# Ordering of the tensor engine's expert phase after the routing and gate tables

A Trainium2 kernel in raw Bass, reviewed for correctness before it was run.

## The reference

~~~python
import jax
import jax.numpy as jnp
from jax import lax
import numpy as np
D_MODEL = 2048
BATCH = 1
SEQ = 512
DEPTH = 1
GRID_W = 64
CTX_LEN = 256
D_POOL = 1024
POOL_WINDOWS = (2, 4, 8, 16)
N_POOL_GROUPS = 4
POOL_GROUP = D_POOL // N_POOL_GROUPS
HG_HEADS = 8
HG_DK = 128
HG_DV = 128
HG_WIDTH = HG_HEADS * HG_DK
CHUNK = 64
N_BRANCH = 2
IN_COLS = D_POOL + 5 * HG_WIDTH + N_BRANCH * D_MODEL
N_EXPERTS = 16
N_EXPERT_GROUPS = 4
EXPERTS_PER_GROUP = N_EXPERTS // N_EXPERT_GROUPS
TOP_K = 2
D_EXPERT = 512
MOE_BLOCK = 128
EPS = 1e-6
kernel_name = 'hybrid_pool_hgrn2_moe_dit'
def rmsnorm(x, w):
    x32 = x.astype(jnp.float32)
    y = x32 * lax.rsqrt(jnp.mean(x32 * x32, axis=-1, keepdims=True) + EPS)
    return (y * w.astype(jnp.float32)).astype(x.dtype)
def window_mean(u, w):
    L = u.shape[2]
    u32 = u.astype(jnp.float32)
    cs = jnp.concatenate([jnp.zeros_like(u32[:, :, :1]), jnp.cumsum(u32, axis=2)], axis=2)
    t = jnp.arange(L)
    lo = jnp.maximum(t - w // 2, 0)
    hi = jnp.minimum(t + w // 2 - 1, L - 1)
    s = jnp.take(cs, hi + 1, axis=2) - jnp.take(cs, lo, axis=2)
    cnt = (hi - lo + 1).astype(jnp.float32)
    return (s / cnt[:, None]).astype(u.dtype)
def pool_mixer(u, w_pg, pool_scale):
    outs = []
    for g, w in enumerate(POOL_WINDOWS):
        ug = u[..., g * POOL_GROUP:(g + 1) * POOL_GROUP]
        outs.append(jnp.einsum('brlc,cd->brld', window_mean(ug, w) - ug, w_pg[g]))
    return jnp.concatenate(outs, axis=-1) * pool_scale
def heads(a):
    b, t = a.shape[:2]
    return a.reshape(b, t, HG_HEADS, -1).transpose(0, 2, 1, 3).astype(jnp.float32)
def hgrn2_inputs(zq, zf_fwd, zf_bwd, zi, lb_fwd, lb_bwd):
    q = heads(jax.nn.silu(zq.astype(jnp.float32)))
    v = heads(zi)
    def gate(zf, lb):
        f = lb + (1.0 - lb) * jax.nn.sigmoid(zf.astype(jnp.float32))
        return heads(1.0 - f), heads(jnp.log(f))
    k_f, lf_f = gate(zf_fwd, lb_fwd)
    k_b, lf_b = gate(zf_bwd, lb_bwd)
    stack = lambda a, b: jnp.stack([a, jnp.flip(b, axis=2)])
    return stack(q, q), stack(k_f, k_b), stack(lf_f, lf_b), stack(v, v)
def hgrn2_scan(q, k, log_f, v, s0):
    T = q.shape[3]
    n = T // CHUNK
    def to_chunks(a):
        return jnp.moveaxis(a.reshape(a.shape[:3] + (n, CHUNK, a.shape[-1])), 3, 0)
    lower = jnp.tril(jnp.ones((CHUNK, CHUNK), dtype=bool))
    def step(S, inp):
        qc, kc, lfc, vc = inp
        b = jnp.cumsum(lfc, axis=-2)
        diff = b[..., :, None, :] - b[..., None, :, :]
        dec = jnp.exp(jnp.where(lower[:, :, None], diff, -jnp.inf))
        attn = jnp.einsum('dbhtk,dbhtsk,dbhsk->dbhts', qc, dec, kc)
        o = (jnp.einsum('dbhtk,dbhkv->dbhtv', qc * jnp.exp(b), S)
             + jnp.einsum('dbhts,dbhsv->dbhtv', attn, vc))
        bl = b[..., -1:, :]
        S = (jnp.exp(bl[..., 0, :])[..., None] * S
             + jnp.einsum('dbhsk,dbhsv->dbhkv', kc * jnp.exp(bl - b), vc))
        return S, o
    sT, o = lax.scan(step, s0, (to_chunks(q), to_chunks(k), to_chunks(log_f), to_chunks(v)))
    o = jnp.moveaxis(o, 0, 3).reshape(v.shape)
    return o, sT
def hgrn2_readout(o2, og, w_norm):
    o = o2[0] + jnp.flip(o2[1], axis=2)
    o = o * lax.rsqrt(jnp.mean(o * o, axis=-1, keepdims=True) + EPS)
    b, _, t, _ = o.shape
    o = o.transpose(0, 2, 1, 3).reshape(b, t, HG_WIDTH)
    return (o * w_norm.astype(jnp.float32) * jax.nn.silu(og.astype(jnp.float32))).astype(og.dtype)
def split_in(z):
    cuts = [D_POOL + j * HG_WIDTH for j in range(6)] + [D_POOL + 5 * HG_WIDTH + D_MODEL]
    return jnp.split(z, cuts, axis=-1)
def branch_merge(p, o2, og, gp, gh, grid, w_pg, pool_scale, hg_norm_w, w_bp, w_bh, w_out):
    b, t, _ = p.shape
    pool = pool_mixer(p.reshape((b,) + grid + (D_POOL,)), w_pg, pool_scale).reshape(b, t, D_POOL)
    hg = hgrn2_readout(o2, og, hg_norm_w)
    m = jax.nn.sigmoid(gp) * (pool @ w_bp) + jax.nn.sigmoid(gh) * (hg @ w_bh)
    return m @ w_out
def token_mixers(hl, hc, w_in, w_pg, pool_scale, hg_norm_w, lb_fwd, lb_bwd, w_bp, w_bh, w_out, need_ctx):
    b, n, _ = hl.shape
    rows = n // GRID_W
    pl, ql, ffl, fbl, il, ogl, gpl, ghl = split_in(hl @ w_in)
    pc, qc, ffc, fbc, ic, ogc, gpc, ghc = split_in(hc @ w_in)
    s0 = jnp.zeros((2, b, HG_HEADS, HG_DK, HG_DV), jnp.float32)
    o_ctx, s_ctx = hgrn2_scan(*hgrn2_inputs(qc, ffc, fbc, ic, lb_fwd, lb_bwd), s0)
    o_lat, _ = hgrn2_scan(*hgrn2_inputs(ql, ffl, fbl, il, lb_fwd, lb_bwd), s_ctx)
    yl = branch_merge(pl, o_lat, ogl, gpl, ghl, (rows, GRID_W), w_pg, pool_scale, hg_norm_w, w_bp, w_bh, w_out)
    if not need_ctx:
        return yl, None
    yc = branch_merge(pc, o_ctx, ogc, gpc, ghc, (1, hc.shape[1]), w_pg, pool_scale, hg_norm_w, w_bp, w_bh, w_out)
    return yl, yc
def moe_ffn(h, w_router, router_bias, w1, w3, w2):
    T, D = h.shape
    scores = jax.nn.sigmoid(h.astype(jnp.float32) @ w_router.astype(jnp.float32))
    sel = scores + router_bias.astype(jnp.float32)
    grp = sel.reshape(T, N_EXPERT_GROUPS, EXPERTS_PER_GROUP)
    grp_score = lax.top_k(grp, 2)[0].sum(-1)
    g_idx = jnp.argmax(grp_score, axis=-1)
    in_grp = jnp.take_along_axis(grp, g_idx[:, None, None], axis=1)[:, 0]
    _, loc = lax.top_k(in_grp, TOP_K)
    e_idx = (g_idx[:, None] * EXPERTS_PER_GROUP + loc).astype(jnp.int32)
    gate = jnp.take_along_axis(scores, e_idx, axis=1)
    gate = gate / jnp.sum(gate, axis=-1, keepdims=True)
    n_assign = T * TOP_K
    flat_e = e_idx.reshape(-1)
    flat_tok = jnp.repeat(jnp.arange(T, dtype=jnp.int32), TOP_K)
    order = jnp.argsort(flat_e)
    se, stok, sgate = flat_e[order], flat_tok[order], gate.reshape(-1)[order]
    counts = jnp.bincount(flat_e, length=N_EXPERTS)
    starts = jnp.cumsum(counts) - counts
    pcounts = (counts + MOE_BLOCK - 1) // MOE_BLOCK * MOE_BLOCK
    pends = jnp.cumsum(pcounts)
    dest = (pends - pcounts)[se] + jnp.arange(n_assign) - starts[se]
    n_blocks = -(-n_assign // MOE_BLOCK) + N_EXPERTS
    buf_tok = jnp.zeros((n_blocks * MOE_BLOCK,), jnp.int32).at[dest].set(stok)
    blk_e = jnp.minimum(jnp.searchsorted(pends, jnp.arange(n_blocks) * MOE_BLOCK, side='right'), N_EXPERTS - 1)
    xb = h[buf_tok].reshape(n_blocks, MOE_BLOCK, D)
    def expert_block(args):
        xblk, e = args
        return (jax.nn.silu(xblk @ w1[e]) * (xblk @ w3[e])) @ w2[e]
    yb = lax.map(expert_block, (xb, blk_e)).reshape(n_blocks * MOE_BLOCK, D)
    return jnp.zeros_like(h).at[stok].add(yb[dest] * sgate[:, None].astype(h.dtype))
def setup_inputs(seed: int = 0) -> dict:
    key = jax.random.key(seed)
    ks = jax.random.split(key, 22)
    D = D_MODEL
    nrm = lambda k, shape, s: jax.random.normal(k, shape, jnp.float32) * s
    return {
        'x': nrm(ks[0], (BATCH, SEQ, D), 1.0),
        'c': nrm(ks[1], (BATCH, D), 1.0),
        'ctx': nrm(ks[2], (BATCH, CTX_LEN, D), 1.0),
        'c_ctx': nrm(ks[3], (D,), 1.0),
        'w_ada': nrm(ks[4], (DEPTH, D, 6 * D), 0.5 * D ** -0.5),
        'b_ada': nrm(ks[5], (DEPTH, 6 * D), 0.01),
        'norm1_w': 1.0 + nrm(ks[6], (DEPTH, D), 0.02),
        'norm2_w': 1.0 + nrm(ks[7], (DEPTH, D), 0.02),
        'w_in': nrm(ks[8], (DEPTH, D, IN_COLS), D ** -0.5),
        'w_pool_group': nrm(ks[9], (DEPTH, N_POOL_GROUPS, POOL_GROUP, POOL_GROUP), POOL_GROUP ** -0.5),
        'pool_scale': 1.0 + nrm(ks[10], (DEPTH, D_POOL), 0.02),
        'hg_norm_w': 1.0 + nrm(ks[11], (DEPTH, HG_WIDTH), 0.02),
        'lb_logits': nrm(ks[12], (2, DEPTH, HG_WIDTH), 0.1),
        'w_branch_pool': nrm(ks[13], (DEPTH, D_POOL, D), D_POOL ** -0.5),
        'w_branch_hgrn': nrm(ks[14], (DEPTH, HG_WIDTH, D), HG_WIDTH ** -0.5),
        'w_out': nrm(ks[15], (DEPTH, D, D), D ** -0.5),
        'w_router': nrm(ks[16], (D, N_EXPERTS), D ** -0.5),
        'router_bias': nrm(ks[17], (N_EXPERTS,), 0.01),
        'w_e1': nrm(ks[18], (DEPTH, N_EXPERTS, D, D_EXPERT), D ** -0.5),
        'w_e3': nrm(ks[19], (DEPTH, N_EXPERTS, D, D_EXPERT), D ** -0.5),
        'w_e2': nrm(ks[20], (DEPTH, N_EXPERTS, D_EXPERT, D), D_EXPERT ** -0.5),
        'final_norm_w': 1.0 + nrm(ks[21], (D,), 0.02),
    }
def reference(x, c, ctx, c_ctx, w_ada, b_ada, norm1_w, norm2_w, w_in, w_pool_group, pool_scale,
              hg_norm_w, lb_logits, w_branch_pool, w_branch_hgrn, w_out, w_router, router_bias,
              w_e1, w_e3, w_e2, final_norm_w):
    b, n, d = x.shape
    sc = jax.nn.silu(c)
    scc = jax.nn.silu(c_ctx)
    lbw = jax.nn.softmax(lb_logits.astype(jnp.float32), axis=1)
    lb = jnp.cumsum(lbw, axis=1) - lbw[:, :1]
    xl, xc = x, ctx
    for i in range(DEPTH):
        last = i == DEPTH - 1
        mod_l = jnp.split((sc @ w_ada[i] + b_ada[i])[:, None, :], 6, axis=-1)
        mod_c = jnp.split(scc @ w_ada[i] + b_ada[i], 6, axis=-1)
        hl = rmsnorm(xl, norm1_w[i]) * (1 + mod_l[1]) + mod_l[0]
        hc = rmsnorm(xc, norm1_w[i]) * (1 + mod_c[1]) + mod_c[0]
        yl, yc = token_mixers(hl, hc, w_in[i], w_pool_group[i], pool_scale[i], hg_norm_w[i],
                              lb[0, i], lb[1, i], w_branch_pool[i], w_branch_hgrn[i], w_out[i], not last)
        xl = xl + mod_l[2] * yl
        hl2 = rmsnorm(xl, norm2_w[i]) * (1 + mod_l[4]) + mod_l[3]
        if last:
            f = moe_ffn(hl2.reshape(-1, d), w_router, router_bias, w_e1[i], w_e3[i], w_e2[i])
            xl = xl + mod_l[5] * f.reshape(xl.shape)
        else:
            xc = xc + mod_c[2] * yc
            hc2 = rmsnorm(xc, norm2_w[i]) * (1 + mod_c[4]) + mod_c[3]
            tokens = jnp.concatenate([hl2.reshape(-1, d), hc2.reshape(-1, d)], axis=0)
            f = moe_ffn(tokens, w_router, router_bias, w_e1[i], w_e3[i], w_e2[i])
            xl = xl + mod_l[5] * f[:b * n].reshape(xl.shape)
            xc = xc + mod_c[5] * f[b * n:].reshape(xc.shape)
    return rmsnorm(xl, final_norm_w)
_drawn_inputs = setup_inputs
def setup_inputs(seed=0):
    import zlib
    import numpy as np
    out = dict(_drawn_inputs(seed))
    spreads = {}
    factors = {'ctx': 8.0,
     'c_ctx': 7.549,
     'b_ada': 3.031,
     'norm1_w': 3.857,
     'norm2_w': 2.689,
     'pool_scale': 7.662,
     'hg_norm_w': 4.297,
     'final_norm_w': 2.759}
    for name, (base, spread) in spreads.items():
        noise = np.random.default_rng([zlib.crc32(name.encode()), seed]).standard_normal(out[name].shape)
        drawn = base * np.exp(spread * noise) if base else spread * noise
        out[name] = jnp.asarray(drawn.astype(out[name].dtype))
    for name, factor in factors.items():
        out[name] = (out[name] * factor).astype(out[name].dtype)
    return out
~~~

## The kernel before

This version failed with a data race:

~~~text
PsumBankConflict: PSUM bank conflict (core 0): PE WRITE(ps) and the earlier DVE READ(ps) both use PSUM bank 2, partitions 0-31, and nothing orders them: the earlier instruction is DVE instruction #1390 and engine PE is only synchronized with DVE instructions through #1385. Two engines may not access one 2048-byte PSUM bank within the same 32-partition quadrant at the same time, reads included and whether or not their bytes overlap (here partitions 0-127 on DVE and 0-127 on PE): the bank is one single-ported RAM per partition and the hardware does not arbitrate. On trn2 the NEFF runs to completion and NRT reports TRAINIUM_NC_ERROR_TYPE_PSUM_COLLISION (NRT_EXEC_COMPLETED_WITH_ERR, code 1004), a colliding read can return corrupted data and a colliding Activation or DVE write is mostly dropped; measured for every pairing of a PE write, an Activation read or write and a DVE read or write in one block, clean across quadrants and across banks. Order the two with a semaphore wait, or put them on different banks. (neuron-cc's scheduler fences such pairs, in a pass concourse does not run; Tile serializes the accesses to each PSUM bank.)
Prior Instruction I-9065 : DVE TensorCopy wait:S[gate_mm]>=2 out=[dt.float32@gate_tab_154_set:[[24, 128], [1, 24]]] in=[dt.float32@ps_set+1024:[[4096, 128], [1, 24]]]  update:S[table_rdy]++1
[cut]
~~~

Parts that the change does not touch are left out, as marked.

~~~python
from contextlib import ExitStack
import numpy as np
import concourse.bass as bass
from concourse import mybir
F32 = mybir.dt.float32
F32R = mybir.dt.float32r
I32 = mybir.dt.int32
U8 = mybir.dt.uint8
ALU = mybir.AluOpType
ACT = mybir.ActivationFunctionType
AX = mybir.AxisListType
ds = bass.ds
P = 128
D = 2048
KT = D // P
SEQ = 512
CTX = 256
NTOK = SEQ // P
NCTX = CTX // P
HEADS = 8
D_POOL = 1024
WINDOWS = (2, 4, 8, 16)
GRID_W = 64
ROWS = SEQ // GRID_W
HALO = 8
PADW = GRID_W + 2 * HALO
LEVELS = 7
NCH = SEQ // P
CTX_LEVELS = 8
E = 16
GROUPS = 4
DX = 512
BLK = 128
NXTRA = 7
NBLK = E + NXTRA
EPS = 1e-6
UNIT = 1024
SLOTS = 6
EH = 6
EP = 6
KB = 1024
BIG = 1 << 20
COL = dict(p=0, q=1024, ff=2048, fb=3072, i=4096, og=5120, gp=6144, gh=8192)
# ... lines 44 to 86 left out
def build(nc, x, c, ctx_tokens, c_ctx, w_ada, b_ada, norm1_w, norm2_w, w_in, w_pool_group, pool_scale,
# ... lines 88 to 102 left out
    mod_d = nc.dram_tensor("mod_rows", [1, 4 * D], F32).ap()
    m_d = nc.dram_tensor("merged", [KT, P, SEQ], F32).ap()
    h2_d = nc.dram_tensor("h2_rows", [SEQ, D], F32).ap()
    y_d = nc.dram_tensor("block_outputs", [NBLK * BLK, D], F32).ap()
    stack = ExitStack()
    with stack:
        base = (nc.sbuf_base + 63) // 64 * 64
        top = (nc.sbuf_usable_end - base) / KB
        def sem(name):
            return stack.enter_context(nc.semaphore(name))
        def psum(name, shape):
            return stack.enter_context(nc.psum_tensor(name, shape, F32))
# ... lines 115 to 169 left out
        QF = [QF_pair[:, 1, :], QF_pair[:, 0, :]]
        KG = [KG_pair[:, 0, :], KG_pair[:, 1, :]]
        TT = [ra.new("T_f", [P, SEQ], F32), ra.new("T_b", [P, SEQ], F32)]
        A = ra.new("A", [P, NCH, P], F32)
        k_mix = ra.new("k_mix", [P, SEQ], F32)
        S = [rb.new("S_f", [P, NCH, P], F32), rb.new("S_b", [P, NCH, P], F32)]
# ... lines 176 to 273 left out
        T_AT = [0] + [sum(SEQ >> k for k in range(1, l)) for l in range(1, LEVELS + 1)]
# ... lines 275 to 287 left out
        ZA, ZB, BF, BB, BD, TR, OB, UB = range(8)
# ... lines 289 to 337 left out
        M_BASE = [32] * 3 + [128] * 4 + [0]
# ... lines 339 to 344 left out
        LG_PART, LG_MM, LG_RDY, LG_SCORE = 1, 2, 3, 4
        COL_M4, COL_M3, COL_SUM, COL_GROUPS, COL_ZERO, COL_EXACT = 1, 2, 3, 4, 5, 6
        x2_T, X2_T, x2T_rdy, X2T = x_T, NTOK + NCTX, xT_act, 2 * (NTOK + NCTX)
        sel_rdy, pos_mm, onehot_rdy, tab_mm, table_rdy = (sem(s) for s in (
            "sel_rdy", "pos_mm", "onehot_rdy", "tab_mm", "table_rdy"))
        e_in = raw_in
        gate_mm, y0_in = sem("gate_mm"), [sem(f"y0_in{i}") for i in range(2)]
# ... lines 352 to 360 left out
        CTX_PIECES, H_PIECES, M_PIECES = 8, 16, 24
        ADA_HALF = KT // 2
        XT_H2 = 2 * (NTOK + NCTX)
        C_U, H_U = 6, 12
        U_H = HEADS * C_U
        U_M = U_H + HEADS * H_U
        S_W = U_M + KT * 6
        C_TILES = ("ff", "fb", "i")
        EARLY = HEADS // 2
        N_EARLY = 3 * EARLY
        C_STATE = (18, 22, 25, 29, 32, 38, 44, U_H + 1)
# ... lines 372 to 381 left out
        H_TILES = ("ff", "fb", "q", "i", "og", "p")
        def split_value(s):
            return SLOTS + s + 1
        E_BASE = [16 * (U_M // SLOTS + KT + 8)] * 4 + [16 * (U_M // SLOTS + KT)] * 2
        @block.sync
        def _(sp):
# ... lines 388 to 506 left out
            for n in range(8, 12):
                load_e(E * 12 - 12 + n, n % EP, piece(E - 1, n))
            sp.wait_ge(table_rdy, 1)
            n_extra = sp.value_load(route_i[0:1, 7:8], min_val=0, max_val=NXTRA)
            with sp.Fori(0, NXTRA) as b:
# ... lines 512 to 521 left out
        def _(pe):
# ... lines 523 to 689 left out
                            pe.wait_ge(ks_rdy, h + 1)
                            if lag:
                                pe.wait_ge(lv_sel, h * 8)
                            level(h, 0)
                            pe.wait_ge(f_rdy, h + 1)
                            pe.wait_ge(fb_rdy, h + 1)
                            level(h, 1)
                        if 7 <= u <= 11:
                            level(h, u - 5)
                        if u == 9:
                            pe.wait_ge(v_ev, h + 1)
                            if lag:
                                pe.wait_ge(kgT_rdy[0], h)
                            for t in range(NCH):
                                last = pe.transpose(ps[:, TR, t * P:(t + 1) * P], vT_sb[:, t * P:(t + 1) * P],
                                                    ident[:])
                            last.then_inc(v_T, 1)
                    if lag:
                        if u == 0:
                            level(hd, 7)
                        if u == 1:
                            pe.wait_ge(v_rdy, hd + 1)
                            turn_kg(0, hd)
                            pe.wait_ge(lv_sel, hd * 8 + 7)
                            turn_kg(1, hd)
                        if u == 2:
                            pe.wait_ge(hg_rdy, hd + 1)
                            chunk_sums(0, hd)
                            chunk_sums(1, hd)
                        if u == 3:
                            outputs(hd)
                        if u == 7:
                            pe.wait_ge(osq_rdy, hd + 1)
                            mm(bank(UB), ones[:], osq[:], start=True, stop=True).then_inc(n_mm, 1)
            lat_scan(0, True, False)
            with pe.Fori(1, HEADS) as h:
                lat_scan(h, True, True)
            lat_scan(HEADS, False, True)
            pe.wait_ge(pool_rdy, HEADS)
            pe.wait_ge(consts_in, 96)
            pe.wait_ge(lv_sel, HEADS * 8)
            pe.wait_ge(gate_rdy, HEADS)
            pe.wait_ge(p_ev, HEADS)
            for t in range(HEADS):
                g, half = t // 2, t % 2
                if t >= 4:
                    pe.wait_ge(pg_ev, t - 3)
                for k in range(2):
                    last = mm(bank((BF, BB, BD, TR)[t % 4]), w_pg[:, g, k, half * P:(half + 1) * P],
                              delta[:, 2 * g + k, :], start=(k == 0), stop=(k == 1))
                last.then_inc(pg_mm, 1)
            def branches(j):
                pe.wait_ge(m_rdy, j + 1)
                for u, a_hi, a_lo, b, p_sem, p_count in ((4, hg_hi, hg_lo, BF, h_split, H_PIECES + 7),
                                                         (5, poolT_hi, poolT_lo, BB, h_split, H_PIECES + 8)):
                    pe.wait_ge(p_sem, p_count)
                    pe.wait_ge(split_done, j * 6 + (SLOTS + U_M + u + 1))
                    for k in range(8):
                        hi, lo = (w[:, u % 2, k * P:(k + 1) * P] for w in (w_hi, w_lo))
                        mm(bank(b), hi, a_hi[:, k, :], start=(k == 0), stop=False)
                        mm(bank(b), hi, a_lo[:, k, :], start=False, stop=False)
                        last = mm(bank(b), lo, a_hi[:, k, :], start=False, stop=(k == 7))
                    last.then_inc(units_done, 1)
            def ada_sum(j):
                pe.wait_ge(ada2_free, j * 4 + 6)
                pe.wait_ge(row_rdy, j + 1)
                mm(ps[0:1, UB, :], ones[:, 0:1], acc[:], start=True, stop=True).then_inc(row_mm, 1)
            pe.wait_ge(pg_ev, HEADS)
            with pe.Fori(0, KT - 1) as j:
                branches(j)
                for u in range(4):
                    if u % 2 == 0:
                        pe.wait_ge((gh_rdy, gp_rdy)[u // 2], j + 2)
                    unit(j * 6 + (U_M + 6 + u), u % 2, u % 2, hl_hi, hl_lo, bank((ZA, ZB)[u // 2]))
                ada_sum(j)
            branches(KT - 1)
            def turn_x2(cb, t):
                pe.wait_ge(x2_rdy, cb * 4 + (4 + t + 1))
                n = cb * 4 + t
                if n == 9:
                    pe.wait_ge(m3_step, 2)
                if n >= 2:
                    pe.wait_ge(x2T_rdy, X2T + n - 1)
                for j in range(4):
                    last = pe.transpose(ps[:, 4 + t % 2, j * P:(j + 1) * P],
                                        x2[:, t, cb * 512 + j * P:cb * 512 + (j + 1) * P], ident[:])
                last.then_inc(x2_T, 1)
            def part_logits(cb):
                pe.wait_ge(x2T_rdy, X2T + cb * 4 + 4)
                pe.wait_ge(ws_rdy, cb + 1)
                for j in range(4):
                    last = mm(ps[32 * j:32 * j + 32, 6, :], w_scaled[:, j, :], x2T[:, j, :], start=(cb == 0),
                              stop=(cb == 3), tile_position=(0, 32 * j))
                last.then_inc(part_mm, 1)
            def project(cb):
                for u in range(8):
                    s = cb * 8 + (S_W + u)
                    pe.wait_ge(split_done, split_value(s))
                    pe.wait_ge(h_split, M_PIECES + u + 1)
                    for t in range(NTOK):
                        if u == 0:
                            pe.wait_ge(w_ev, cb * 4 + (t + 1))
                        if cb == 0 and u == 0 and t == 2:
                            pe.wait_ge(ph_rdy, KT + 1)
                        if cb == 0 and u == 0 and t == 3:
                            pe.wait_ge(m_rdy, KT + 1)
                        for kk in range(2):
                            k = 2 * u + kk
                            hi, lo = (w[:, u % 2, kk * 512:(kk + 1) * 512] for w in (w_hi, w_lo))
                            a_hi, a_lo = (m[:, k, t * P:(t + 1) * P] for m in (m_hi, m_lo))
                            mm(bank(t), a_hi, hi, start=(k == 0), stop=False)
                            mm(bank(t), a_hi, lo, start=False, stop=False)
                            last = mm(bank(t), a_lo, hi, start=False, stop=(k == KT - 1))
                        if u == 7 and t < NTOK - 1:
                            last.then_inc(w_mm, 1)
                    last.then_inc(units_done, 1)
                    if cb and u in (1, 2):
                        turn_x2(cb - 1, 2 * u - 2)
                        turn_x2(cb - 1, 2 * u - 1)
                    if cb and u == 4:
                        part_logits(cb - 1)
            project(0)
            ada_sum(KT - 1)
            project(1)
            project(2)
            pe.wait_ge(col_rdy, COL_SUM)
            pe.wait_ge(x2T_rdy, X2T + 8)
            mm(bank(TR, E), ones[:], m3_part[:], start=True, stop=True).then_inc(m3_step, 1)
            project(3)
            for t in range(NTOK):
                turn_x2(3, t)
            part_logits(3)
            pe.wait_ge(lg_step, LG_PART)
            pe.wait_ge(col_rdy, COL_GROUPS)
            pe.wait_ge(w_ev, 20)
            for t in range(NTOK):
                last = mm(ps[:, 0, t * E:(t + 1) * E], osq[:, t * P:(t + 1) * P], group_sum[:], start=True, stop=True)
            last.then_inc(lg_step, 1)
            pe.wait_ge(col_rdy, COL_EXACT)
            def keep_busy(n):
                for _ in range(n):
                    mm(bank(UB), upper_r[:], m_hi[:, 8, :], start=True, stop=True)
            keep_busy(20)
            pe.wait_ge(sel_rdy, 1)
            counts = ps[:, 1, 0:(NTOK + 1) * E]
            chosen = chosen_r[:].rearrange("p t e -> p (t e)")
            mm(counts, upper_r[:], chosen, start=True, stop=False, skip_group_check=True)
            for s in range(1, NTOK + 1):
                last = mm(counts[:, s * E:], ones_r[:], chosen[:, 0:(NTOK + 1 - s) * E], start=False,
                          stop=(s == NTOK), skip_group_check=True)
            last.then_inc(pos_mm, 1)
            keep_busy(24)
            pe.wait_ge(onehot_rdy, 1)
            for n in range(2 * NTOK):
                last = mm(ps[:, 3, 0:NBLK + 1], slot_1[:, n, :], block_tok_r[:, n, :], start=(n == 0),
                          stop=(n == 2 * NTOK - 1))
            last.then_inc(tab_mm, 1)
            pe.wait_ge(gate_mm, 1)
            for z in range(2):
                for n in range(2 * NTOK):
                    last = mm(ps[:, 2, 0:NBLK + 1], slot_1[:, n, :], block_gate[:, z, n, :],
                              start=(z == 0 and n == 0), stop=(z == 1 and n == 2 * NTOK - 1))
            last.then_inc(gate_mm, 1)
            keep_busy(12)
            def e_unit(g, slot, parts):
                pe.wait_ge(e_split, g + (2 * EP + 1))
                for b, n, a_hi, a_lo, start, stop in parts:
                    hi, lo = (w[:, slot, n * 512:(n + 1) * 512] for w in (e_hi, e_lo))
                    mm(bank(b), a_hi, hi, start=start, stop=False)
                    mm(bank(b), a_hi, lo, start=False, stop=False)
                    last = mm(bank(b), a_lo, hi, start=False, stop=stop)
                last.then_inc(e_units, 1)
            def up_unit(g, slot, q, b):
                e_unit(g, slot, [(b, kk, xe_hi[:, 2 * q + kk, :], xe_lo[:, 2 * q + kk, :],
                                   2 * q + kk == 0, 2 * q + kk == KT - 1) for kk in range(2)])
            def down_unit(g, slot, q):
                k = q // 2
                e_unit(g, slot, [(2 + 2 * (q % 2) + n, n, actT_hi[:, k, :], actT_lo[:, k, :], k == 0, k == 3)
                                  for n in range(2)])
            def turn_x(b, part):
                if part == 0:
                    pe.wait_ge(xe_in, b * 16 + 16)
                if isinstance(b, int) and b == 1:
                    if part == 2:
                        pe.wait_ge(xe_rdy, 6)
                elif not isinstance(b, int) or b:
                    pe.wait_ge(xe_rdy, b * 4 + (part + 1))
                    pe.wait_ge(actT_rdy, b + 1)
                for j in range(4):
                    last = pe.transpose(ps[:, x_bank(b, part), j * P:(j + 1) * P],
                                        xe[:].rearrange("t (p k) -> t k p", k=KT)[:, 4 * part + j, :], ident[:])
                last.then_inc(xe_T, 1)
            def turn_act(b):
                pe.wait_ge(act_rdy, b + 1)
                for j in range(4):
                    last = pe.transpose(ps[:, 6, j * P:(j + 1) * P],
                                        act[:].rearrange("t (p k) -> t k p", k=4)[:, j, :], ident[:])
                last.then_inc(act_T, 1)
            def x_ready(b):
                pe.wait_ge(xe_rdy, b * 4 + 6)
            for part in range(4):
                turn_x(0, part)
            for q in range(16):
                if q < 8 and q % 2 == 0:
                    pe.wait_ge(xe_rdy, q // 2 + 3)
                up_unit(q, q % EH, q % 8, q // 8)
                if 6 <= q <= 9:
                    turn_x(1, q - 6)
            with pe.Fori(1, E) as e:
                for q in range(24):
                    if q < 8 and q % 2 == 0:
                        pe.wait_ge(xe_rdy, e * 4 + (q // 2 + 3))
                    g = e * 24 + (q - 8)
                    if q == 0:
                        pe.wait_ge(u_rdy, e)
                    if q == 8:
                        pe.wait_ge(act_rdy, e)
                    if q == 16:
                        pe.wait_ge(actT_rdy, e + 2)
                        pe.wait_ge(y_ev, e * 4)
                    if q < 16:
                        up_unit(g, (q + 4) % EH, q % 8, q // 8)
                    else:
                        down_unit(g, (q + 4) % EH, q - 16)
                    if q == 2:
                        turn_act(e - 1)
                    if 17 <= q <= 20:
                        turn_x(e + 1, q - 17)
            x_ready(E)
            turn_act(E - 1)
            pe.wait_ge(actT_rdy, E + 2)
            pe.wait_ge(y_ev, 4 * E)
            for q in range(8):
                down_unit(E * 24 - 8 + q, (q + 4) % EH, q)
            n_extra = pe.value_load(route_i[0:1, 7:8], min_val=0, max_val=NXTRA)
            with pe.Fori(0, NXTRA) as b:
                with pe.If(b < n_extra):
                    for part in range(4):
                        turn_x(b + (E + 1), part)
                    x_ready(b + (E + 1))
                    pe.wait_ge(u_rdy, b + E)
                    pe.wait_ge(act_rdy, b + E)
                    for q in range(16):
                        up_unit(b * 24 + (E * 24 + q), q % EH, q % 8, q // 8)
                    turn_act(b + E)
                    pe.wait_ge(actT_rdy, b + (E + 3))
                    pe.wait_ge(y_ev, b * 4 + 4 * (E + 1))
                    for q in range(8):
                        down_unit(b * 24 + (E * 24 + 16 + q), (q + 4) % EH, q)
                pe.nop()
        @block.scalar
        def _(act_e):
            own = Chain(act_e, a_own)
            activate = act_e.activation
            act_e.sem_inc(gp_rdy, 1)
            act_e.sem_inc(gh_rdy, 1)
            act_e.sem_inc(y_ev, 4)
            act_e.wait_ge(vecT_rdy, 1)
            activate(cs[:], vecT[:, 0:2 * KT].rearrange("p (z k) -> p z k", z=2), ACT.Sigmoid).then_inc(c_sg, 1)
            act_e.wait_ge(lb_in, 1)
            activate(lb_tmp[:, 1, :], lb_tmp[:, 0, :], ACT.Exp).then_inc(lb_exp, 1)
            for r in range(0, NTOK + NCTX, 3):
                for n in range(r, r + 3):
                    act_e.wait_ge(x_in[n % 3], 16 * (n // 3 + 1))
                    own.wait()
                    own.did(activate(square_junk[:], x_tok[:, n % 3, :], ACT.Square, accum_out=stat[:, 0, n:n + 1]))
                own.wait()
                act_e.nop().then_inc(ssq_rdy, 1)
                act_e.wait_ge(var_rdy, r // 3 + 1)
                activate(stat[:, 2, r:r + 3], stat[:, 1, r:r + 3], ACT.Sqrt).then_inc(std_rdy, 1)
                for n in range(r, r + 3):
                    act_e.wait_ge(x_T, n + 1)
                    for g in (0, 2):
                        dst = xT_ctx[:, 4 * g:4 * g + 4, n * P:(n + 1) * P] if n < NCTX else \
                            xT_lat[:, 4 * g:4 * g + 4, (n - NCTX) * P:(n - NCTX + 1) * P]
                        act_e.copy(dst, bank(g).rearrange("p (j t) -> p j t", j=4)).then_inc(xT_act, 1)
            def hi(s, slot, hslot, uses):
                act_e.wait_ge(raw_in[slot], uses)
                act_e.wait_ge(units_done, s + 1)
                act_e.copy(w_hi[:, hslot, :], raw[:, slot, :]).then_inc(hi_done, 1)
            def mod_out(g):
                act_e.wait_ge(ada_mm, ADA_HALF * (g + 1))
                if g == 0:
                    act_e.wait_ge(mod_0, 1)
                for q in range(2):
                    last = act_e.copy(mod01_row[32 * q:32 * q + 2, g, :], ps[32 * q:32 * q + 2, OB + g, :])
                last.then_inc(mod_rdy, 1)
            def ctx_hi(n):
                act_e.wait_ge(h_rdy, n + (1 if n < CTX_PIECES // 2 else 5))
                act_e.copy(hc_hi[:, 2 * n:2 * n + 2, :], xT_ctx[:, 2 * n:2 * n + 2, :]).then_inc(h_hi, 1)
            def w_hi_unit(s):
                hi(s, s % SLOTS, s % 2, 16 * (s // SLOTS + 1))
            act_e.wait_ge(split_done, SLOTS)
            mod_out(0)
            w_hi_unit(0)
            for n in range(CTX_PIECES // 2):
                ctx_hi(n)
            for s in range(1, N_EARLY + 1):
                w_hi_unit(s)
            mod_out(1)
            for n in range(CTX_PIECES // 2, CTX_PIECES):
                ctx_hi(n)
            def ctx_copies(hd):
                act_e.wait_ge(ctx_state, hd + 1)
                act_e.wait_ge(c_v_T, hd + 1)
                act_e.copy(c_v[:].rearrange("p t v -> p (t v)"), ps[:, OB, CTX:2 * CTX]).then_inc(c_v_rdy, 1)
                act_e.wait_ge(c_kg_T, hd + 1)
                act_e.copy(c_kgT[:].rearrange("p z t k -> p (z t k)"), bank(UB)).then_inc(c_kgT_rdy, 1)
            def hl_hi_piece(n):
                act_e.wait_ge(h_rdy, n + (CTX_PIECES // 2 + 1 if n < CTX_PIECES // 2 else CTX_PIECES + 1))
                act_e.copy(hl_hi[:, 2 * n:2 * n + 2, :], xT_lat[:, 2 * n:2 * n + 2, :]).then_inc(h_hi, 1)
            for s in range(N_EARLY, U_H):
                h, i, half = ctx_unit(s)
                w_hi_unit(s + 1)
                for hd in range(HEADS - 1):
                    if s == C_STATE[hd]:
                        ctx_copies(hd)
                if half:
                    act_e.wait_ge(units_done, 2 + s + 1)
                    if i == 0:
                        act_e.wait_ge(ff_taken, h)
                        activate(c_sig[:, 0, :], ctx_bank(h, 0), ACT.Sigmoid).then_inc(c_sig_f, 1)
                    if i == 1:
                        if h >= 2:
                            act_e.wait_ge(fb_taken, h - 1)
                        activate(c_sig[:, 1 + h % 2, :], ctx_bank(h, 1), ACT.Sigmoid).then_inc(c_sig_b, 1)
                    if i == 2:
                        if h >= 2:
                            act_e.wait_ge(c_v_T, h - 1)
                        act_e.copy(c_vT[:, h % 2, :], ctx_bank(h, 2)).then_inc(c_v_ev, 1)
                if h >= EARLY and (i, half) in ((0, 0), (2, 0)):
                    hl_hi_piece(2 * (h - EARLY) + i // 2)
            def mix(hd, idx):
                if idx == 1:
                    act_e.wait_ge(kf_rdy, hd + 1)
                    act_e.wait_ge(kb_rdy, hd + 1)
                else:
                    act_e.wait_ge(lv_up[0], hd * LEVELS + (idx - 1))
                    act_e.wait_ge(lv_up[1], hd * LEVELS + (idx - 1))
                    act_e.wait_ge(lv_mm, hd * 8 + idx)
                half = 1 << (idx - 1)
                act_e.copy(k_mix[:].rearrange("p (n two h) -> p n two h", two=2, h=half),
                           halves(KG_pair[:], 0, SEQ, half)).then_inc(km_rdy, 1)
            def kgT_copy(z, hd):
                act_e.wait_ge(kg_T[z], hd + 1)
                act_e.wait_ge(u_mm[z], hd + 1)
                act_e.copy(kgT[z][:].rearrange("p t k -> p (t k)"), bank((TR, BF)[z], (NCH - 1) * P)
                           ).then_inc(kgT_rdy[z], 1)
            def lat_scan(h, main, lag):
                hd = h - 1
                for u in range(H_U if main else 9):
                    if main:
                        hi(h * H_U + (U_H + u + 1), (u + 1) % SLOTS, (u + 1) % 2,
                           h * 32 + 16 * (U_H // SLOTS + (u + 1) // SLOTS + 1))
                        if lag and u == 0:
                            mix(hd, 7)
                        if u >= 6:
                            mix(h, u - 5)
                        done = h * H_U + (2 + U_H + u + 1)
                        if not lag and u == 1:
                            ctx_copies(HEADS - 1)
                        if not lag and u == 3:
                            act_e.wait_ge(ctx_state, HEADS + 1)
                        if u == 1:
                            act_e.wait_ge(units_done, done)
                            if lag:
                                act_e.wait_ge(gate_rdy, h)
                            activate(sig_a[:], bank(ZA), ACT.Sigmoid).then_inc(sig_f, 1)
                        if u == 3:
                            act_e.wait_ge(units_done, done)
                            if lag:
                                act_e.wait_ge(fb_rdy, h)
                            activate(sig_b[:], bank(ZB), ACT.Sigmoid).then_inc(sig_bw, 1)
                        if u == 5:
                            act_e.wait_ge(units_done, done)
                            act_e.wait_ge(ff_rdy, h + 1)
                            activate(sig_a[:], bank(ZA), ACT.Sigmoid).then_inc(sig_q, 1)
                        if u == 7:
                            act_e.wait_ge(units_done, done)
                            if lag:
                                act_e.wait_ge(v_T, h)
                            act_e.copy(vT_sb[:], bank(ZB)).then_inc(v_ev, 1)
                        if u == 9:
                            act_e.wait_ge(units_done, done)
                            act_e.wait_ge(lv_mm, h * 8 + 1)
                            activate(sig_a[:], bank(ZA), ACT.Sigmoid).then_inc(sig_og, 1)
                        if u == 10:
                            act_e.wait_ge(v_T, h + 1)
                            if lag:
                                act_e.wait_ge(o_mm, h)
                            act_e.copy(v_sb[:].rearrange("p t v -> p (t v)"), bank(TR)).then_inc(v_rdy, 1)
                        if u == 11:
                            act_e.wait_ge(units_done, done)
                            if lag:
                                act_e.wait_ge(pool_rdy, h)
                            else:
                                act_e.wait_ge(pad_rdy, 1)
                            act_e.copy(up[:, :, HALO:HALO + GRID_W], bank(ZB).rearrange("p (r w) -> p r w", w=GRID_W)
                                       ).then_inc(p_ev, 1)
                    elif u < 4:
                        hi(U_M + u + 1, u + 1, (u + 1) % 2, 16 * (U_M // SLOTS + 1))
# ... lines 1091 to 1226 left out
            AHEAD = EH - 1
            for q in range(AHEAD):
                e_hi_unit(q, q, 16 * (q // 2 // EP + 1))
            act_e.wait_ge(table_rdy, 1)
            for part in range(4):
                x_hi(0, part)
            for q in range(16):
# ... lines 1234 to 1238 left out
                if q in (10, 12, 14, 15):
                    part = (10, 12, 14, 15).index(q)
                    act_e.wait_ge(e_units, EH + (10 + 2 * part))
                    x_hi(1, part)
            act_e.wait_ge(table_rdy, 2)
            with act_e.Fori(1, E) as e:
                for q in range(24):
# ... lines 1246 to 1284 left out
        def _(dve):
# ... lines 1286 to 1681 left out
            R = lambda i: rt[:, i, :]
            R3 = lambda i: rt[:, i, :].rearrange("p (t e) -> p t e", e=E)
            R4 = lambda i: rt[:, i, :].rearrange("p (g a) -> p g a", a=4)
            SM = lambda i: rt_small[:, i, :]
# ... lines 1686 to 1795 left out
            dve.wait_ge(tab_mm, 1)
            dve.tensor_copy(table_i[:, 0:NBLK], ps[:, 3, 0:NBLK]).then_inc(table_rdy, 1)
            own.did(dve.tensor_copy(gate_hi[:], gate_w[:]))
            own.wait()
# ... lines 1800 to 1829 left out
            AHEAD = EH - 1
            for q in range(1, AHEAD):
                e_lo_unit(q, q)
            dve.wait_ge(gate_mm, 2)
            dve.tensor_copy(gate_tab[:], ps[:, 2, 0:NBLK + 1]).then_inc(table_rdy, 1)
            for part in range(4):
                x_lo(0, part)
# ... lines 1837 to 1895 left out
        def _(pool):
# ... lines 1897 to 2042 left out
            pool.wait_ge(y_out, 16 * NTOK)
            pool.wait_ge(table_rdy, 1)
            def gather(b, column):
                own.wait()
# ... lines 2047 to 2100 left out
PER = dict(lat_v=30, lat_p=29, merge_v=13)
_INS = ["x", "c", "ctx", "c_ctx", "w_ada", "b_ada", "norm1_w", "norm2_w", "w_in", "w_pool_group", "pool_scale",
# ... lines 2103 to 2125 left out
def kernel(**inputs):
# ... lines 2127 to 2130 left out
    def give(name, a):
        a = np.ascontiguousarray(a)
        arrays[f"in_{name}"] = a
        args.append(nc.dram_tensor(f"in_{name}", a.shape, mybir.dt.from_np(a.dtype), kind="ExternalInput").ap())
# ... lines 2135 to 2138 left out
    out = nc.dram_tensor("out_0", (1, SEQ, D), F32, kind="ExternalOutput").ap()
# ... lines 2140 to 2143 left out
~~~

## The change

The kernel builds two per-block tables through PSUM: token indices in bank 3 and gate weights in bank 2. VectorE copies both to SBUF and counts the copies on `table_rdy`. The change makes TensorE wait for the second copy before it transposes the first gathered expert block into PSUM, so that the banks that held the tables can be reused. The gate table stays off the critical path of the token gather, which still starts after the first count.

~~~diff
--- before.py
+++ after.py
@@ -886,8 +886,9 @@
                                         act[:].rearrange("t (p k) -> t k p", k=4)[:, j, :], ident[:])
                 last.then_inc(act_T, 1)
             def x_ready(b):
                 pe.wait_ge(xe_rdy, b * 4 + 6)
+            pe.wait_ge(table_rdy, 2)
             for part in range(4):
                 turn_x(0, part)
             for q in range(16):
                 if q < 8 and q % 2 == 0:
~~~

## The check

The check is the build for the chip, then a run in the instruction-level simulator with its race detector on. The run must end, and the outputs must be finite and agree with the reference within bounds. The ways it can end:

A. it passes
B. a data race: two accesses to the same memory (SBUF, PSUM or DRAM) that nothing orders, a PSUM bank conflict among them
C. a semaphore race: a wait that different increments can meet, or an increment or clear that is not ordered with a wait and can change what the wait sees
D. deadlock or hang: instructions wait on each other for ever, whether the build finds the cycle, the simulator stops, or the run times out
E. NaN or inf turns up in an output or on the way
F. wrong values: finite, but they differ from the reference by more than the check allows
G. a read of memory that was never written or still holds another tile's data, or an access out of bounds
H. the build refuses the kernel: no space, an operand or instruction that the hardware rules do not allow, or a check of the builder such as low-precision accumulation
I. the chip stops the program with an error

## The review, before the run

**Bank 2, the reported conflict.** PE writes the gate sums with `mm(ps[:, 2, 0:NBLK + 1], ...)` and raises `gate_mm` to 2. DVE waits `gate_mm, 2`, reads the bank in `tensor_copy(gate_tab[:], ps[:, 2, 0:NBLK + 1])`, and that same instruction increments `table_rdy`.

After its gate matmuls PE runs only `keep_busy(12)`, on bank UB = 7, and then `turn_x(0, part)`. For block 0 `turn_x` waits only for `xe_in`, which says nothing of the gate copy. The new `pe.wait_ge(table_rdy, 2)` stands before all four parts. The increment is on the reading instruction, so it fires when the read is complete. PE is then synchronized with DVE through #1390, where the report had #1385.

**Count of `table_rdy`.** In the text shown it has two increments, both on DVE and in program order: the `table_i` copy, then the `gate_tab` copy. The tool message confirms the second (`update:S[table_rdy]++1`). ScalarE already waits for 2 before its expert loop. The new wait is outside every loop. One engine raises the counter, so no competing increment can meet it.

**Deadlock.** This is the main risk of a new PE wait. DVE must reach the copy without anything PE does after the wait.
- `gate_mm` reaches 2 in PE's own earlier code.
- Between the tables DVE runs `e_lo_unit(q, q)` for q = 1..4. These fill slots 1 to 4 of EH = 6 for the first time, so they should need no expert matmul.
- ScalarE issues its five `e_hi_unit` calls before `wait_ge(table_rdy, 1)` and before any `x_hi`.
- `x_lo(0, part)`, which needs the transposes, comes after the `gate_tab` copy.
- In the failed run #1390 had already executed. Instructions #1386 to #1389 fit the four `e_lo` units, and the earlier transposes could only feed `x_hi` and `x_lo`.

No cycle is visible.

**Other banks at the start of the expert phase.**
- Bank 3: the `table_i` read precedes the `gate_tab` read on DVE, so the wait covers it too.
- Bank 1: the counts are consumed before `onehot_rdy`, which PE waits for.
- Bank 0: the group sums are consumed before `sel_rdy`.
- Banks 4 and 5: `part_logits(3)` waits `x2T_rdy` for all 16 transposes.
- Banks 2 to 5 in `down_unit`: guarded by `actT_rdy` and `y_ev`. The initial `sem_inc(y_ev, 4)` meets `e * 4` at e = 1.
- Block 1: part 2 waits `xe_rdy, 6`. `x_ready(0)` names the same value, so all of block 0 is evacuated.

**SBUF reuse.** PE reads `slot_1` and `block_gate` before it raises `xe_T`. Writers of `xe_hi` and `xe_lo` follow `xe_T`, so they follow these reads even if the buffers overlap. The first gather had completed in the failed run if PE passed `xe_in`, with no earlier report.

**gate_tab readers.** ScalarE waits `table_rdy, 2` before the loop that evacuates outputs. The Pool engine waits only for 1. That is right for the gather's index table, but its remaining code is not shown.

**Values.** The table matmuls cover all 24 columns with one `start` and one `stop`. The two z terms add in one bank group, with no other group opened there between them. The change touches no data, shape or dtype.

**Least trust.** The expert phase after the old stopping point: the `x_bank` mapping, and Pool or DVE code that might use `gate_tab` or a bank with a wait for 1 only. The failed run did not get past this point, so a second fault of the same edit could hide there. Nothing in the visible waits points to one.

Chances: A 0.85, B 0.07, C 0.01, D 0.03, E 0.005, F 0.02, G 0.01, H 0.003, I 0.002.

Forecast: A.

## The result

The version passed the check. It also gave the right result on a Trainium2 chip.

## Why

The earlier run decides what was wrong. It reported that a PE write and DVE instruction #1390 "both use PSUM bank 2, partitions 0-31, and nothing orders them". The DVE instruction is the copy of the gate table: it waits for `gate_mm` at 2 and updates `table_rdy`. PE was synchronized with DVE only through #1385.

**The unordered write.** PE fills bank 2 with the gate sums and raises `gate_mm`. It then runs `keep_busy(12)` in bank UB, which `range(8)` makes 7, and reaches `turn_x(0, part)`. For block 0 the function waits only for `pe.wait_ge(xe_in, b * 16 + 16)`, at part 0. Neither the `b == 1` branch nor the `elif` applies when `b` is the integer 0. So nothing there names the gate copy.

That the colliding write is one of these transposes is an inference, since the body of `x_bank` is not printed. The visible alternatives fit worse: `up_unit` writes banks 0 and 1, and the first `down_unit` comes later, behind `actT_rdy` and `y_ev`.

**Why the wait closes it.** `pe.wait_ge(table_rdy, 2)` stands ahead of all four parts. The second increment sits on the reading instruction: `dve.tensor_copy(gate_tab[:], ps[:, 2, 0:NBLK + 1]).then_inc(table_rdy, 1)`. The PSUM page of the Trainium skill says that an increment attached to an engine instruction fires on its completion, so the read is over when PE passes.

The checker counts synchronization as "through" an instruction number. PE's view therefore moves from #1385 to #1390 and covers every earlier DVE read as well. That includes the `table_i` copy out of bank 3 and any DVE reads of the routing sums in banks 0 and 1.

**Why it does not hang.** In PE's order the gate matmuls and `last.then_inc(gate_mm, 1)` come before the new wait. In DVE's order the wait for `gate_mm` at 2 comes directly before the copy, and `x_lo(0, part)`, which needs the transposes, comes after it. So, as far as the printed code shows, DVE needs from PE only work that PE has already issued; the body of `e_lo_unit`, which DVE runs before the copy, is not printed. The wait lies outside every loop, and the two printed `table_rdy` increments meet its value exactly. The run that passed confirms that the copy is reached.

**Slips that would have broken it (none was run).**
- A wait for 1 is met by the `table_i` copy, which reads bank 3 and precedes the gate copy. The same conflict would remain.
- The wait placed before the gate matmuls would close a cycle. PE would wait at `table_rdy` 2 ahead of its own `gate_mm` increment, and DVE would wait for that increment ahead of the copy.
- The wait placed after the four `turn_x(0, part)` calls would come too late for those writes.
- A required count that grows inside the expert loop would exceed the two printed increments.

**Numbers.** The change adds no arithmetic and moves no data. The gate sums still form one group in bank 2, opened at `z == 0 and n == 0` and closed at the last `z`, `n`.

**Not settled.** Only one report of the failed run is printed, so it does not show whether this was the only unordered pair in the old version. The passing run shows only that none was found with the wait in place. The cost in time of holding PE until the gate copy ends is not shown.

## On a chip

A simulator pass leaves timing open: the PSUM page of the Trainium skill says that the hardware does not arbitrate a bank collision, and that reads near the edge of the overlap can be wrong without an error being raised. Here the result states that the version also gave the right result on a Trainium2 chip, and the ordering of bank 2 rests on the semaphore wait in the code and not on how long the instructions take.

## The review in hindsight

The forecast was right. The step that decided it was "The increment is on the reading instruction, so it fires when the read is complete", joined to the move from #1385 to #1390. The deadlock trace was also sound: it placed `gate_mm` before the wait in PE's order and `x_lo(0, part)` after the copy in DVE's order.

Two steps were weaker than they sounded. The statements for banks 0 and 1, such as "the counts are consumed before `onehot_rdy`", were given as facts without a quoted reader. The prefix argument already used for bank 3 would have covered all earlier DVE reads of those banks at once.

The review also went straight to `turn_x(0, part)` as the colliding write without setting `up_unit` aside, whose banks 0 and 1 are printed; `down_unit` it did treat, as guarded by `actT_rdy` and `y_ev`. The forecast did not hang on this, since the new wait stands before all of these writes in PE's order.

## What to carry to other kernels

When a PSUM bank passes from one phase to the next, find the last read or write of it on each other engine and check that the next writer waits, directly or through a third engine, for an increment carried by that instruction itself or by a later compute instruction or drain of the same engine. Check the exact count: a semaphore shared by two copies can be passed at 1 while the bank in question is released only at 2. Then place the new wait in both engines' code order and confirm that everything the reader needs from the waiting engine, directly or through a third engine, is issued before the wait. Look hardest at the first trip of a phase, where a helper may skip the waits that later trips have.
